# Pool and TensorE reordering around the S5 layer: rotation-table building split around the second norm, and S5 input matmuls issued ahead of output matmuls

A Trainium2 kernel in raw Bass, reviewed for correctness before it was run.

## The reference

~~~python
import math
import jax, jax.numpy as jnp
from jax import lax
import numpy as np
D_MODEL = 2048
BATCH = 1
SEQ = 256
DEPTH = 2
CHUNK = 64
EPS = 1e-6
D_MIX = D_MODEL
D_LRU = D_MIX // 2
LRU_BLOCKS = 16
LRU_BLOCK = D_LRU // LRU_BLOCKS
CONV_WIDTH = 4
LRU_C = 8.0
HEAD_DIM = 64
N_Q_HEADS = (D_MIX - D_LRU) // HEAD_DIM
N_KV_HEADS = 2
Q_PER_KV = N_Q_HEADS // N_KV_HEADS
Q_DIM = N_Q_HEADS * HEAD_DIM
KV_DIM = N_KV_HEADS * HEAD_DIM
IN_COLS = 2 * D_LRU + Q_DIM + 2 * KV_DIM
WINDOW = 128
WINDOW_CHUNKS = WINDOW // CHUNK
S5_GROUP = 16
S5_GROUPS = D_MODEL // S5_GROUP
S5_STATE = 64
D_FF = 4 * D_MODEL
N_EVEN = (DEPTH + 1) // 2
N_ODD = DEPTH // 2
NEG_INF = -1e30
kernel_name = "hybrid_rglru_swa_sink_s5_trunk"
def rmsnorm(x, g):
    xf = x.astype(jnp.float32)
    y = xf * lax.rsqrt(jnp.mean(xf * xf, axis=-1, keepdims=True) + EPS) * g.astype(jnp.float32)
    return y.astype(x.dtype)
def _linear_combine(c1, c2):
    a1, b1 = c1
    a2, b2 = c2
    return a1 * a2, a2 * b1 + b2
def causal_depthwise_conv(x, w, b):
    L = x.shape[1]
    xp = jnp.pad(x, ((0, 0), (CONV_WIDTH - 1, 0), (0, 0)))
    y = b + xp[:, 0:L] * w[0]
    for k in range(1, CONV_WIDTH):
        y = y + xp[:, k:k + L] * w[k]
    return y
def rg_lru(x, w_a, b_a, w_x, b_x, lam):
    B_, L, _ = x.shape
    xf = x.astype(jnp.float32)
    xb = xf.reshape(B_, L, LRU_BLOCKS, LRU_BLOCK)
    r = jax.nn.sigmoid(jnp.einsum('blhi,hij->blhj', xb, w_a.astype(jnp.float32)).reshape(B_, L, D_LRU)
                       + b_a.astype(jnp.float32))
    i = jax.nn.sigmoid(jnp.einsum('blhi,hij->blhj', xb, w_x.astype(jnp.float32)).reshape(B_, L, D_LRU)
                       + b_x.astype(jnp.float32))
    log_a = -LRU_C * r * jax.nn.softplus(-lam.astype(jnp.float32))
    a = jnp.exp(log_a)
    u = jnp.sqrt(-jnp.expm1(2.0 * log_a)) * (i * xf)
    _, h = lax.associative_scan(_linear_combine, (a, u), axis=1)
    return h
def swa_sink_attention(q, k, v, q_gain, k_gain, sinks):
    B_, L = q.shape[:2]
    n_chunks = L // CHUNK
    q = rmsnorm(q.astype(jnp.float32), q_gain)
    k = rmsnorm(k.astype(jnp.float32), k_gain)
    v = v.astype(jnp.float32)
    qc = q.reshape(B_, n_chunks, CHUNK, N_KV_HEADS, Q_PER_KV, HEAD_DIM)
    def band(t):
        t = t.reshape(B_, n_chunks, CHUNK, N_KV_HEADS, HEAD_DIM)
        tp = jnp.pad(t, ((0, 0), (WINDOW_CHUNKS - 1, 0), (0, 0), (0, 0), (0, 0)))
        return jnp.concatenate([tp[:, s:s + n_chunks] for s in range(WINDOW_CHUNKS)], axis=2)
    kb, vb = band(k), band(v)
    chunk_idx = jnp.arange(n_chunks)[:, None]
    key_slot = jnp.arange(WINDOW_CHUNKS * CHUNK)[None, :] // CHUNK
    valid = chunk_idx >= (WINDOW_CHUNKS - 1 - key_slot)
    scores = jnp.einsum('bnqkgd,bnjkd->bnkgqj', qc, kb) * (HEAD_DIM ** -0.5)
    scores = jnp.where(valid[None, :, None, None, None, :], scores, NEG_INF)
    sink = sinks.astype(jnp.float32).reshape(N_KV_HEADS, Q_PER_KV)[None, None, :, :, None, None]
    m = jnp.maximum(jnp.max(scores, axis=-1, keepdims=True), sink)
    p = jnp.exp(scores - m)
    denom = jnp.sum(p, axis=-1, keepdims=True) + jnp.exp(sink - m)
    o = jnp.einsum('bnkgqj,bnjkd->bnqkgd', p / denom, vb)
    return o.reshape(B_, L, Q_DIM)
def s5_grouped(u, lam_re, lam_im, log_step, b_re, b_im, c_re, c_im, d_skip):
    B_, L, _ = u.shape
    uf = u.astype(jnp.float32).reshape(B_, L, S5_GROUPS, S5_GROUP)
    lam = lax.complex(lam_re.astype(jnp.float32), lam_im.astype(jnp.float32))
    step = jnp.exp(log_step.astype(jnp.float32))[:, None]
    lam_bar = jnp.exp(lam * step)
    b = lax.complex(b_re.astype(jnp.float32), b_im.astype(jnp.float32))
    b_bar = ((lam_bar - 1.0) / lam)[:, :, None] * b
    bu = jnp.einsum('blgh,gph->blgp', uf.astype(jnp.complex64), b_bar)
    a = jnp.broadcast_to(lam_bar, bu.shape)
    _, h = lax.associative_scan(_linear_combine, (a, bu), axis=1)
    c = lax.complex(c_re.astype(jnp.float32), c_im.astype(jnp.float32))
    y = jnp.real(jnp.einsum('blgp,ghp->blgh', h, c)) \
        + d_skip.astype(jnp.float32).reshape(S5_GROUPS, S5_GROUP) * uf
    return y.reshape(B_, L, D_MODEL)
def setup_inputs(seed: int = 0) -> dict:
    key = jax.random.key(seed)
    ks = jax.random.split(key, 32)
    f32 = jnp.float32
    nrm = lambda k, shape, s: jax.random.normal(k, shape, f32) * s
    x = jax.random.normal(ks[0], (BATCH, SEQ, D_MODEL), f32)
    mix_norm_e = 1.0 + nrm(ks[1], (N_EVEN, D_MODEL), 0.02)
    w_in_e = nrm(ks[2], (N_EVEN, D_MODEL, IN_COLS), D_MODEL ** -0.5)
    conv_w = nrm(ks[3], (N_EVEN, CONV_WIDTH, D_LRU), CONV_WIDTH ** -0.5)
    conv_b = nrm(ks[4], (N_EVEN, D_LRU), 0.01)
    lru_wa = nrm(ks[5], (N_EVEN, LRU_BLOCKS, LRU_BLOCK, LRU_BLOCK), LRU_BLOCK ** -0.5)
    lru_ba = nrm(ks[6], (N_EVEN, D_LRU), 0.01)
    lru_wx = nrm(ks[7], (N_EVEN, LRU_BLOCKS, LRU_BLOCK, LRU_BLOCK), LRU_BLOCK ** -0.5)
    lru_bx = nrm(ks[8], (N_EVEN, D_LRU), 0.01)
    a_pow = jax.random.uniform(ks[9], (N_EVEN, D_LRU), f32, 0.9, 0.999)
    s = a_pow ** (1.0 / LRU_C)
    lru_lambda = jnp.log(s) - jnp.log1p(-s)
    q_gain = 1.0 + nrm(ks[10], (N_EVEN, HEAD_DIM), 0.02)
    k_gain = 1.0 + nrm(ks[11], (N_EVEN, HEAD_DIM), 0.02)
    sinks = nrm(ks[12], (N_EVEN, N_Q_HEADS), 0.5)
    w_out_e = nrm(ks[13], (N_EVEN, D_MIX, D_MODEL), D_MIX ** -0.5)
    mix_norm_o = 1.0 + nrm(ks[14], (N_ODD, D_MODEL), 0.02)
    n_idx = jnp.broadcast_to(jnp.arange(S5_STATE, dtype=f32), (N_ODD, S5_GROUPS, S5_STATE))
    s5_lam_re = -0.5 + nrm(ks[15], (N_ODD, S5_GROUPS, S5_STATE), 0.01)
    s5_lam_im = jnp.pi * n_idx + nrm(ks[16], (N_ODD, S5_GROUPS, S5_STATE), 0.01)
    s5_log_step = jax.random.uniform(ks[17], (N_ODD, S5_GROUPS), f32, math.log(1e-3), math.log(1e-1))
    s5_b_re = nrm(ks[18], (N_ODD, S5_GROUPS, S5_STATE, S5_GROUP), (2 * S5_GROUP) ** -0.5)
    s5_b_im = nrm(ks[19], (N_ODD, S5_GROUPS, S5_STATE, S5_GROUP), (2 * S5_GROUP) ** -0.5)
    s5_c_re = nrm(ks[20], (N_ODD, S5_GROUPS, S5_GROUP, S5_STATE), 0.5)
    s5_c_im = nrm(ks[21], (N_ODD, S5_GROUPS, S5_GROUP, S5_STATE), 0.5)
    s5_d = nrm(ks[22], (N_ODD, D_MODEL), 1.0)
    w_glu = nrm(ks[23], (N_ODD, D_MODEL, 2 * D_MODEL), D_MODEL ** -0.5)
    ffn_norm = 1.0 + nrm(ks[24], (DEPTH, D_MODEL), 0.02)
    w_up = nrm(ks[25], (DEPTH, D_MODEL, D_FF), D_MODEL ** -0.5)
    w_down = nrm(ks[26], (DEPTH, D_FF, D_MODEL), D_FF ** -0.5)
    return {"x": x, "mix_norm_e": mix_norm_e, "w_in_e": w_in_e, "conv_w": conv_w, "conv_b": conv_b,
            "lru_wa": lru_wa, "lru_ba": lru_ba, "lru_wx": lru_wx, "lru_bx": lru_bx,
            "lru_lambda": lru_lambda, "q_gain": q_gain, "k_gain": k_gain, "sinks": sinks,
            "w_out_e": w_out_e, "mix_norm_o": mix_norm_o, "s5_lam_re": s5_lam_re,
            "s5_lam_im": s5_lam_im, "s5_log_step": s5_log_step, "s5_b_re": s5_b_re,
            "s5_b_im": s5_b_im, "s5_c_re": s5_c_re, "s5_c_im": s5_c_im, "s5_d": s5_d,
            "w_glu": w_glu, "ffn_norm": ffn_norm, "w_up": w_up, "w_down": w_down}
def reference(x, mix_norm_e, w_in_e, conv_w, conv_b, lru_wa, lru_ba, lru_wx, lru_bx, lru_lambda,
              q_gain, k_gain, sinks, w_out_e, mix_norm_o, s5_lam_re, s5_lam_im, s5_log_step,
              s5_b_re, s5_b_im, s5_c_re, s5_c_im, s5_d, w_glu, ffn_norm, w_up, w_down):
    B_, L, _ = x.shape
    split_at = [D_LRU, 2 * D_LRU, 2 * D_LRU + Q_DIM, 2 * D_LRU + Q_DIM + KV_DIM]
    for layer in range(DEPTH):
        j = layer // 2
        if layer % 2 == 0:
            h = rmsnorm(x, mix_norm_e[j])
            proj = h @ w_in_e[j]
            x_br, gate_br, q, k, v = jnp.split(proj, split_at, axis=-1)
            x_br = causal_depthwise_conv(x_br, conv_w[j], conv_b[j])
            y_lru = rg_lru(x_br, lru_wa[j], lru_ba[j], lru_wx[j], lru_bx[j], lru_lambda[j]) \
                * jax.nn.gelu(gate_br.astype(jnp.float32))
            y_att = swa_sink_attention(q.reshape(B_, L, N_Q_HEADS, HEAD_DIM),
                                       k.reshape(B_, L, N_KV_HEADS, HEAD_DIM),
                                       v.reshape(B_, L, N_KV_HEADS, HEAD_DIM),
                                       q_gain[j], k_gain[j], sinks[j])
            mixed = jnp.concatenate([y_lru, y_att], axis=-1).astype(x.dtype)
            x = x + mixed @ w_out_e[j]
        else:
            h = rmsnorm(x, mix_norm_o[j])
            y = s5_grouped(h, s5_lam_re[j], s5_lam_im[j], s5_log_step[j], s5_b_re[j], s5_b_im[j],
                           s5_c_re[j], s5_c_im[j], s5_d[j])
            g = jax.nn.gelu(y).astype(x.dtype) @ w_glu[j]
            val, gate = jnp.split(g, 2, axis=-1)
            x = x + val * jax.nn.sigmoid(gate)
        h = rmsnorm(x, ffn_norm[layer])
        x = x + jnp.square(jax.nn.relu(h @ w_up[layer])) @ w_down[layer]
    return x
_drawn_inputs = setup_inputs
def setup_inputs(seed=0):
    import zlib
    import numpy as np
    out = dict(_drawn_inputs(seed))
    spreads = {}
    factors = {'mix_norm_e': 6.058,
     'conv_b': 8.342,
     'lru_ba': 48.781,
     'lru_bx': 46.082,
     'q_gain': 8.0,
     'k_gain': 8.0,
     'sinks': 8.0,
     'mix_norm_o': 184.435,
     's5_lam_re': 200.0,
     'ffn_norm': 8.0}
    for name, (base, spread) in spreads.items():
        noise = np.random.default_rng([zlib.crc32(name.encode()), seed]).standard_normal(out[name].shape)
        drawn = base * np.exp(spread * noise) if base else spread * noise
        out[name] = __import__('jax').numpy.asarray(drawn.astype(out[name].dtype))
    for name, factor in factors.items():
        out[name] = (out[name] * factor).astype(out[name].dtype)
    return out
~~~

## The kernel before

This version passed the check below.

Parts that the change does not touch are left out, as marked.

~~~python
from contextlib import ExitStack, contextmanager
import math
import concourse.bass as bass
from concourse import mybir
F32 = mybir.dt.float32
F32R = mybir.dt.float32r
ACT = mybir.ActivationFunctionType
ALU = mybir.AluOpType
AX = mybir.AxisListType
P = 128
D = 2048
L = 256
KC = D // P
EPS = 1e-6
DL = D // 2
LC = DL // P
NKV = 2
HD = 64
CH = 64
NCH = L // CH
QKV0 = 2 * DL
LRU_C = 8.0
FF = 4 * D
QTR = FF // D
UK = 4
NU = KC // UK
TW = 2 * P
NT = 64
TPC = 4
SH = 16
TROW = 2 * TPC * L + 2 * TPC * SH
TWO_PI_INV = 1.0 / (2.0 * math.pi)
MAGIC = 1.5 * 2.0 ** 23
PI_HI = 6.28125
PI_MID = 0.0019350051879882812
PI_LO = 2.0 * math.pi - PI_HI - PI_MID
PI_CLAMP = 3.1415925
P_Q = 0
P_KV = P_Q + 4
P_XB = P_KV + 1
P_GT = P_XB + 4
P_OUT = P_GT + 4
P_MLP0 = P_OUT + 8
P_GLU = P_MLP0 + 16 * QTR
P_MLP1 = P_GLU + 16
P_END = P_MLP1 + 16 * QTR
G_MIX0, G_MIX1, G_FF0, G_FF1, C_D, C_CW, C_CB = 0, 16, 32, 48, 64, 80, 112
N_PCOL = 120
C_BA, C_BX, C_LAM, C_QG, C_KG = 0, 8, 16, 24, 25
N_PCOL2 = 26
N_PAR = 21
class Tally:
# ... lines 53 to 55 left out
    def value(self):
        return self.start + self.count
    def skip(self, n):
        self.count += n
        self.seen += n
    def inc(self, ins):
        ins.then_inc(self.sem, 1)
        self.skip(1)
    def wait(self, eng, n=1):
        self.skip(n)
        eng.wait_ge(self.sem, self.value)
    def again(self, eng):
        eng.wait_ge(self.sem, self.value)
@contextmanager
def trips(eng, n, *per_trip):
    entry = [t.value for t, _ in per_trip]
    seen = [t.seen for t, _ in per_trip]
    with eng.Fori(0, n) as i:
        for (t, k), at in zip(per_trip, entry):
            t.start, t.count = at + i * k, 0
# ... lines 76 to 80 left out
def trunk_kernel(nc, x, mix_norm_e, w_in_e, conv_w, conv_b, lru_wa, lru_ba, lru_wx, lru_bx, lru_lambda,
# ... lines 82 to 85 left out
    with ctx:
        def sb(name, shape, dt=F32, on=ctx):
            return on.enter_context(nc.sbuf_tensor(name, shape, dt))
        def sem(name):
            return ctx.enter_context(nc.semaphore(name))
        tab_d = nc.dram_tensor("s5_tables", (KC, P, 2 * TPC * L), F32, kind="Internal").ap()
        bbar_d = nc.dram_tensor("s5_bbar", (KC, P, 2 * TPC * SH), F32, kind="Internal").ap()
        xT = sb("xT", [P, KC, L])
        with ExitStack() as o:
            xc = sb("xc", [P, LC, L], on=o)
            lr = sb("lr", [P, LC, L], on=o)
            li = sb("li", [P, LC, L], on=o)
            lt = sb("lt", [P, LC, L], on=o)
        with ExitStack() as o:
            qv = sb("qv", [P, LC + 1, L], on=o)
            qr = sb("qr", [P, LC + 1, L], on=o)
            qt = sb("qt", [P, LC + 1, L], on=o)
        with ExitStack() as o:
            tab = sb("tab", [P, 2, 2, TPC, L], on=o)
            bch = sb("bch", [P, KC, 2 * TPC * SH], on=o)
            craw = sb("craw", [P, 2, KC, HD], on=o)
        A1 = sb("A1", [P, KC, 2 * L], F32R)
        with ExitStack() as o:
            braw = sb("braw", [P, 2, NT, SH], on=o)
            btmp = sb("btmp", [P, 2, NT, SH], on=o)
# ... lines 111 to 119 left out
        Wl = sb("Wl", [P, NU, UK, TW], F32R)
        with ExitStack() as o:
            xin = sb("xin", [P, 2, D], on=o)
        with ExitStack() as o:
            ab = sb("ab", [P, 2, 2, 2, L], on=o)
            zb = sb("zb", [P, 2, 2, L], on=o)
# ... lines 126 to 162 left out
        ps = ctx.enter_context(nc.psum_tensor("ps", [P, 4, 512], F32))
        px = ctx.enter_context(nc.psum_tensor("px", [P, 4, 512], F32))
# ... lines 165 to 214 left out
        def gain(col):
            return pcol[:, bass.ds(col, 1)]
        def double_pairs(eng, n_pairs, body, *per_pair, first=0, last=0):
            for j in range(first):
                body(j, j % 2)
            mid = (n_pairs - first - last) // 2
            if mid:
                with trips(eng, mid, *per_pair) as i:
                    body(i * 2 + first, 0)
                    body(i * 2 + (first + 1), 1)
            for j in range(n_pairs - last, n_pairs):
                body(j, j % 2)
        @block.sync
        def _(sp):
            for i in range(2):
                sp.dma_start(xin[:, i, :], x[0, i * P:(i + 1) * P, :]).then_inc(x_loaded[i], 16)
            def load_pair(g, wide, row0, col0):
                for s in range(NU):
                    if not (isinstance(g, int) and g == 0):
                        sp.wait_ge(lo_split, (g - 1) * NU + (s + 1))
                    src = wide[bass.ds(row0 + s * UK * P, UK * P), bass.ds(col0, TW)]
                    sp.dma_start(raw[:, s], src.rearrange("(c p) n -> p c n", p=P)).then_inc(landed[s], 16)
            def load_mlp(g0, layer):
                with sp.Fori(0, QTR) as q:
                    with sp.Fori(0, 8) as j:
                        load_pair(q * 16 + j + g0, w_up[layer], 0, q * D + j * TW)
                    with sp.Fori(0, 8) as j:
                        load_pair(q * 16 + j + (g0 + 8), w_down[layer], q * D, j * TW)
            load_pair(0, w_in, 0, QKV0)
            with sp.Fori(1, 5) as j:
                load_pair(j + P_Q, w_in, 0, j * TW + QKV0)
            with sp.Fori(0, 8) as j:
                load_pair(j + P_XB, w_in, 0, j * TW)
            with sp.Fori(0, 8) as j:
                load_pair(j + P_OUT, w_out, 0, j * TW)
            load_mlp(P_MLP0, 0)
# ... lines 251 to 263 left out
            for c in range(2):
                load_tables(c, c)
            with sp.Fori(1, KC // 2) as i:
                for b in range(2):
                    load_tables(i * 2 + b, b)
            with sp.Fori(1, 8) as j:
                for h in range(2):
                    load_pair(j * 2 + (h + P_GLU), w_gl, 0, j * TW + h * D)
            load_mlp(P_MLP1, 1)
            with sp.Fori(0, KC // 2) as i:
                sp.wait_ge(out_c, i + 1)
                sp.dma_start(out[0].rearrange("(a p) d -> p a d", p=P)[:, :, bass.ds(i * TW, TW)],
# ... lines 276 to 279 left out
        def _(pe):
# ... lines 281 to 289 left out
            for g in range(2):
                mm(row[64 * g:64 * g + 64, 274:274 + NT], ones[0:1, 0:64], steps[:, g], start=True, stop=True)
                last = mm(row[64 * g:64 * g + 64, 274 + NT:274 + NT + LC], ones[0:1, 0:64], snk[:, g],
                          start=True, stop=True)
            last.then_inc(par_t, 1)
            for i in range(2):
# ... lines 296 to 304 left out
            def pair(g, d, A, ready=None, base=0, per_unit=0):
                b = 2 * d
                if not (isinstance(g, int) and g < 2):
                    pe.wait_ge(pair_read, g - 1)
                for s in range(NU):
# ... lines 310 to 327 left out
            def channel_sum(n):
                pe.wait_ge(squared, 8 * n)
                mm(px[:, 3, 0:L], ones[:, :], ss[:, 0], start=True, stop=False)
                mm(px[:, 3, 0:L], ones[:, :], ss[:, 1], start=False, stop=True).then_inc(rms_sum, 1)
            def phase(g0, n, A, **ready):
                def body(j, d):
# ... lines 334 to 345 left out
            for i in range(LC + 1):
                last = mm(px[:, i // 2, (i % 2) * L:(i % 2) * L + L] if i < LC else ps[:, 0, 0:L],
                          hones[:, :], qt[:, i, :], start=True, stop=True)
            last.then_inc(qk_sum, 1)
            for w in range(3):
# ... lines 351 to 354 left out
            def scores(i):
                if i >= 2:
                    pe.wait_ge(expd, i - 1)
                for n in range(NCH):
                    for h in range(2):
# ... lines 360 to 362 left out
                        last = mm(px[half, i % 2, n * P:n * P + nk], qT[half, i, n * CH:n * CH + CH],
                                  kd[half, i // 4, k0:k0 + nk], start=True, stop=True)
                last.then_inc(scored, 1)
            scores(0)
            for i in range(LC):
# ... lines 368 to 376 left out
                pe.wait_ge(p_copied, i + 1)
                pe.wait_ge(v_ready, 1)
                if i >= 1:
                    pe.wait_ge(a2_ready, i)
                for n in range(NCH):
                    for h in range(2):
                        nk = P if n else CH
                        last = mm(px[64 * h:64 * h + 64, 3, n * CH:n * CH + CH],
                                  vw[0:nk, max(n - 1, 0), 64 * (i // 4):64 * (i // 4) + 64],
                                  pt[0:nk, i % 2, n, 64 * h:64 * h + 64], start=True, stop=True)
                last.then_inc(att_o, 1)
            pe.wait_ge(wax_loaded, 64)
            for c in range(LC):
                pe.wait_ge(conv_done, c + 1)
                if c >= 2:
                    pe.wait_ge(gates_sg, c - 1)
                for k in range(2):
                    last = mm(px[:, c % 2, k * L:k * L + L], wax[:, k, c, :], xc[:, c, :], start=True, stop=True)
                last.then_inc(gates_mm, 1)
            if stop < 2:
                return
            phase(P_OUT, 8, A2, ready=a2_ready, base=KC)
            def mlp(g0, a1_at, a1_unit, a2_at, norm):
                def up(j, d, q=0, quarter0=True):
                    pair(q * 16 + j + g0, (g0 + d) % 2, A1, a1_ready, a1_at, a1_unit)
                    if quarter0 and isinstance(j, int) and j == 0:
                        channel_sum(norm)
                def down(j, d, q=0):
                    pair(q * 16 + j + (g0 + 8), (g0 + d) % 2, A2, a2_ready, q * 8 + a2_at, 2)
                double_pairs(pe, 8, up, first=2)
                double_pairs(pe, 8, down)
                with pe.Fori(1, QTR) as q:
                    double_pairs(pe, 8, lambda j, d: up(j, d, q, False))
                    double_pairs(pe, 8, lambda j, d: down(j, d, q))
            mlp(P_MLP0, 8, 2, 16, 2)
            if stop < 3:
                return
            channel_sum(3)
            pe.wait_ge(pair_read, P_GLU)
            def s5_prepare(c, b):
                pe.wait_ge(s5_mask, c + 1)
                for k in range(2):
                    nc.tensor.transpose(px[:, 2, k * P:k * P + P],
                                        bx[:, b, k].rearrange("p j g h -> p (j g h)"), ident[:, :])
                for k in range(2):
                    last = nc.tensor.transpose(px[:, 2, (2 + k) * P:(3 + k) * P], cx[:, b, k], ident[:, :])
                last.then_inc(s5_tr, 1)
            def s5_in(t, c, b, tl):
                if not isinstance(t, int) or t >= 2:
                    pe.wait_ge(s5_rot, t - 1)
                if tl == 0:
                    pe.wait_ge(s5_neg, c + 1)
                    pe.wait_ge(u_ready, c + 1)
                rows = slice(32 * tl, 32 * tl + 32)
                for k in range(2):
                    last = mm(px[:, tl % 2, k * L:k * L + L], lhs5[rows, b, k, :], uc[rows, b, :],
                              start=True, stop=True)
                last.then_inc(s5_bu, 1)
            def s5_out(t, b, tl):
                pe.wait_ge(s5_cs, t + 1)
                pe.wait_ge(s5_sn, t + 1)
                own = slice(32 * tl, 32 * tl + 32)
                y, d = ps[own, b, 0:L], tl % 2
                mm(y, lhs5[:, b, 2, own], cdb[:, d, 0, 0], start=True, stop=False)
                mm(y, ncim[:, b, 1, own], cdb[:, d, 0, 1], start=False, stop=False)
                mm(y, ncim[:, b, 0, own], cdb[:, d, 1, 1], start=False, stop=False)
                mm(y, ncim[:, b, 1, own], cdb[:, d, 1, 0], start=False, stop=True).then_inc(s5_y, 1)
            def s5_trip(i, more):
                for tl in range(2 * TPC):
                    t, c, b = i * (2 * TPC) + tl, i * 2 + tl // TPC, tl // TPC
                    if tl % TPC == 0 and (not isinstance(c, int) or c >= 2):
                        pe.wait_ge(s5_yf, c - 1)
                    s5_out(t, b, tl % TPC)
                    if tl % TPC == 1 and (b == 0 or more):
                        s5_prepare(c + 1, 1 - b)
                    n = tl + 2
                    if n < 2 * TPC or more:
                        s5_in(t + 2, i * 2 + n // TPC, (n // TPC) % 2, n % TPC)
            s5_prepare(0, 0)
            for tl in range(2):
                s5_in(tl, 0, 0, tl)
            s5_trip(0, True)
            with pe.Fori(1, KC // 2 - 1) as i:
                s5_trip(i, True)
            s5_trip(KC // 2 - 1, False)
            if stop < 4:
                return
            phase(P_GLU, 16, A2, ready=a2_ready, base=48, per_unit=4)
            mlp(P_MLP1, 16, 2, 64, 4)
            for i in range(KC // 2):
                pe.wait_ge(x_final, 73 + i)
                if i >= 2:
                    pe.wait_ge(out_c, i - 1)
                for a in range(2):
                    for c in range(2):
                        last = nc.tensor.transpose(px[:, i % 2, (2 * a + c) * P:(2 * a + c + 1) * P],
                                                   xT[:, 2 * i + c, a * P:a * P + P], ident[:, :])
                last.then_inc(out_t, 1)
        @block.scalar
        def _(act):
            fn = nc.scalar.activation
            def rows(col, src, n):
                act.dma_start(prow[col:col + n, :], src.rearrange("(c p) -> c p", p=P)).then_inc(par_loaded, 16)
            def rows2(col, src, n):
                act.dma_start(prow2[col:col + n, :], src.rearrange("(c p) -> c p", p=P)).then_inc(par_loaded, 16)
            rows(G_MIX0, mix_norm_e[0], KC)
            rows(G_MIX1, mix_norm_o[0], KC)
            rows(G_FF0, ffn_norm[0], KC)
            rows(G_FF1, ffn_norm[1], KC)
            rows(C_D, s5_d[0], KC)
            for k in range(4):
                rows(C_CW + k * LC, conv_w[0, k], LC)
            rows(C_CB, conv_b[0], LC)
            rows2(C_BA, lru_ba[0], LC)
            rows2(C_BX, lru_bx[0], LC)
            rows2(C_LAM, lru_lambda[0], LC)
            for col, src in ((C_QG, q_gain), (C_KG, k_gain)):
                for h in range(2):
                    act.dma_start(prow2[col:col + 1, h * HD:h * HD + HD], src).then_inc(par_loaded, 16)
            act.dma_start(lrow[0:NT, :], s5_lam_re[0].rearrange("(j g) p -> j (g p)", g=2)).then_inc(par_loaded, 16)
            act.dma_start(lrow[NT:P, :], s5_lam_im[0].rearrange("(j g) p -> j (g p)", g=2)).then_inc(par_loaded, 16)
            act.dma_start(srow[0:1, 0:2 * NT], s5_log_step).then_inc(par_loaded, 16)
            act.dma_start(srow[0:1, 2 * NT:], sinks).then_inc(par_loaded, 16)
            for k, s5_b in enumerate((s5_b_re, s5_b_im)):
                act.dma_start(braw[:, k], s5_b[0].rearrange("(j g) p h -> (g p) j h", g=2)).then_inc(b_loaded, 16)
            act.wait_ge(zeroed, 1)
            for k, w in enumerate((lru_wa, lru_wx)):
                for h in range(2):
                    half = slice(64 * h, 64 * h + 64)
                    act.dma_start(wax[half, k, :, half],
                                  w[0].rearrange("(c h) i j -> h i c j", h=2)[h]).then_inc(wax_loaded, 16)
            hi = Tally(op_hi)
            xf = Tally(x_final)
            hid = Tally(hid_ready)
            var = Tally(rms_var)
            root = Tally(rms_root)
            gate = Tally(gated)
            act.preload_act_table(ACT.Copy)
            act.wait_ge(par_ready, 1)
            for i in range(KC // 2):
                act.wait_ge(xt_done, i + 1)
                src = px[:, i % 3, :].rearrange("p (c t) -> p c t", c=2)
                fn(xT[:, 2 * i:2 * i + 2, :], src, ACT.Copy)
                for c in range(2):
                    last = fn(A1[:, 2 * i + c, 0:L], src[:, c], ACT.Copy, scale=gain(G_MIX0 + 2 * i + c))
                hi.inc(last)
            def split(g, s):
                act.wait_ge(landed[s], (g + 1) * 16)
                if not (isinstance(g, int) and g == 0):
                    act.wait_ge(unit_done, (g - 1) * NU + (s + 1))
                fn(Wh[:, s], raw[:, s], ACT.Copy).then_inc(hi_split, 1)
            def pair(g, d, nxt=True, before=None):
                if nxt:
                    for s in range(NU):
# ... lines 531 to 538 left out
            def operand_from_x(j, col):
                xf.wait(act)
                for c in range(2):
                    last = fn(A1[:, bass.ds(j * 2 + c, 1), 0:L], xT[:, bass.ds(j * 2 + c, 1), :], ACT.Copy,
# ... lines 543 to 605 left out
            def out_pair(j, d):
                pair(j + P_OUT, (P_OUT + d) % 2)
                operand_from_x(j, G_FF0)
            double_pairs(act, 8, out_pair, (hi, 2), (xf, 2))
            def mlp(g0, last_gain, final):
                def up(j, d, q=0, quarter0=True):
                    pair(q * 16 + j + g0, (g0 + d) % 2,
                         before=rms if quarter0 and isinstance(j, int) and j == 0 else None)
                    hid.wait(act)
                    c = (g0 + d) % 2
                    hi.inc(fn(A2[:, bass.ds(j * 2, 2), 0:L], cross[:, c], ACT.Copy))
                def down(j, d, q=0, nxt=True):
                    pair(q * 16 + j + (g0 + 8), (g0 + d) % 2, nxt=nxt)
                double_pairs(act, 8, up, (hi, 2), (hid, 2), first=2)
                double_pairs(act, 8, down)
                with trips(act, QTR - 2, (hi, 8), (hid, 8)) as q:
                    double_pairs(act, 8, lambda j, d: up(j, d, q + 1, False), (hi, 2), (hid, 2))
                    double_pairs(act, 8, lambda j, d: down(j, d, q + 1))
                double_pairs(act, 8, lambda j, d: up(j, d, QTR - 1, False), (hi, 2), (hid, 2))
                xf.skip(8 * (QTR - 1))
                if not final:
                    double_pairs(act, 8, lambda j, d: down(j, d, QTR - 1))
                    xf.skip(8)
                else:
                    double_pairs(act, 8, lambda j, d: down(j, d, QTR - 1, nxt=not (isinstance(j, int) and j == 7)),
                                 last=2)
            mlp(P_MLP0, G_MIX1, False)
# ... lines 633 to 638 left out
            def s5_masks(c, b):
                if not isinstance(c, int) or c >= 2:
                    act.wait_ge(s5_tr, c - 1)
                for g in range(2):
# ... lines 643 to 662 left out
            s5_masks(1, 1)
            def s5_chunk(c, b, gelu=True, more=2):
                if more >= 1:
                    s5_stationary(c + 1, 1 - b)
                if gelu:
                    s5_gelu(c - 1, 1 - b)
                if more >= 2:
                    s5_masks(c + 2, b)
            s5_chunk(0, 0, gelu=False)
            s5_chunk(1, 1)
            with trips(act, KC // 2 - 2, (hi, 2)) as i:
                s5_chunk(i * 2 + 2, 0)
                s5_chunk(i * 2 + 3, 1)
            s5_chunk(KC - 2, 0, more=1)
            s5_chunk(KC - 1, 1, more=0)
            s5_gelu(KC - 1, 1)
            if stop < 4:
                return
            act.preload_act_table(ACT.Sigmoid)
            def glu(j, d):
                c = (P_GLU + d) % 2
                pair(j + P_GLU, c)
                if d == 1:
                    act.wait_ge(pair_read, j + (P_GLU + 1))
                    gate.inc(fn(cross[:, c], cross[:, c], ACT.Sigmoid))
                    xf.wait(act)
                    for k in range(2):
                        last = fn(A1[:, bass.ds(j + (k - 1), 1), 0:L], xT[:, bass.ds(j + (k - 1), 1), :], ACT.Copy,
                                  scale=gain(j + (G_FF1 + k - 1)))
                    hi.inc(last)
            double_pairs(act, 16, glu, (hi, 1), (xf, 1), (gate, 1))
            mlp(P_MLP1, None, True)
            for i in range(KC // 2):
                act.wait_ge(out_t, i + 1)
# ... lines 697 to 699 left out
        def _(dve):
            tt, ts, stt = nc.vector.tensor_tensor, nc.vector.tensor_scalar, nc.vector.scalar_tensor_tensor
            seq = Tally(dve_seq)
            hi = Tally(op_hi)
            sums = Tally(rms_sum)
            root = Tally(rms_root)
            gate = Tally(gated)
            def link(ins):
                seq.inc(ins)
                seq.again(dve)
            dve.wait_ge(par_t, 1)
            row = px[:, 3]
# ... lines 712 to 733 left out
            W = [s5w[:, k, :] for k in range(20)]
# ... lines 735 to 753 left out
            S = [ls[:, k, :] for k in range(6)]
# ... lines 755 to 813 left out
            rs2 = rs[:, :].unsqueeze(1).to_broadcast([P, 2, L])
            def pair(g, d, nxt=True, before=None):
                if nxt:
                    for s in range(NU):
# ... lines 818 to 841 left out
            double_pairs(dve, 4, lambda j, d: projection(j + P_XB, (P_XB + d) % 2,
                                                         xb[:, bass.ds(j * 2, 2), 3:3 + L]), (seq, 2))
            double_pairs(dve, 4, lambda j, d: projection(j + P_GT, (P_GT + d) % 2,
                                                         gT[:, bass.ds(j * 2, 2), :]), (seq, 2))
            if stop < 1:
                return
# ... lines 848 to 920 left out
            def mlp(g0, final):
                def up(j, d, q=0, quarter0=True):
                    c = (g0 + d) % 2
                    pair(q * 16 + j + g0, c, before=rms if quarter0 and isinstance(j, int) and j == 0 else None)
                    link(tt(cross[:, c], cross[:, c], rs2, ALU.mult))
                    stt(cross[:, c], cross[:, c], 0.0, cross[:, c], ALU.max, ALU.mult).then_inc(hid_ready, 1)
                    hi.wait(dve)
                    k = bass.ds(j * 2, 2)
                    tt(A2[:, k, L:2 * L], cross[:, c], A2[:, k, 0:L].bitcast(F32), ALU.subtract).then_inc(a2_ready, 1)
                def down(j, d, q=0, nxt=True):
                    c = (g0 + d) % 2
                    pair(q * 16 + j + (g0 + 8), c, nxt=nxt)
                    residual(j, c)
                double_pairs(dve, 8, up, (hi, 2), (seq, 2), first=2)
                double_pairs(dve, 8, down)
                with trips(dve, QTR - 2, (hi, 8), (seq, 8)) as q:
                    double_pairs(dve, 8, lambda j, d: up(j, d, q + 1, False), (hi, 2), (seq, 2))
                    double_pairs(dve, 8, lambda j, d: down(j, d, q + 1))
                double_pairs(dve, 8, lambda j, d: up(j, d, QTR - 1, False), (hi, 2), (seq, 2))
                double_pairs(dve, 8, lambda j, d: down(j, d, QTR - 1,
                                                       nxt=not (final and isinstance(j, int) and j == 7)), last=2)
            mlp(P_MLP0, False)
            if stop < 3:
                return
            rms()
            def s5_u(c, b):
                k = bass.ds(c, 1)
                if not isinstance(c, int) or c >= 2:
                    dve.wait_ge(s5_yf, c - 1)
                stt(uc[:, b:b + 1], xT[:, k, :], gain(c + G_MIX1), rs[:, :].unsqueeze(1), ALU.mult, ALU.mult)\
# ... lines 951 to 953 left out
            def s5_scan(t, tl, b):
                d = tl % 2
                dve.wait_ge(s5_z, t + 1)
                if not (isinstance(t, int) and t < 2):
                    dve.wait_ge(s5_sn, t - 1)
                for k in range(2):
# ... lines 960 to 962 left out
                dve.wait_ge(s5_g, t + 1)
                if not (isinstance(t, int) and t < 2):
                    dve.wait_ge(s5_y, t - 1)
                tt(cdb[:, d, 0], gb[:, d], comps(tab[:, b, 0, tl % TPC]), ALU.mult).then_inc(s5_cs, 1)
# ... lines 967 to 969 left out
            def s5_lo(c, b):
                hi.wait(dve)
                k = bass.ds(c, 1)
                tt(A2[:, k, L:2 * L], yb[:, b:b + 1], A2[:, k, 0:L].bitcast(F32), ALU.subtract).then_inc(a2_ready, 1)
            def s5_trip(i, first=False, more=True):
                for tl in range(2 * TPC):
                    t, b = i * (2 * TPC) + tl, tl // TPC
                    c = i * 2 + b
                    if tl + 1 < 2 * TPC:
                        s5_rotate_at(t + 1, tl + 1, i, (tl + 1) // TPC)
                    elif more:
                        s5_rotate_at(t + 1, 0, i + 1, 0)
                    if tl % TPC == 1:
                        if not (first and b == 0):
                            s5_finish(c - 1, 1 - b)
                        if b == 0 or more:
                            s5_u(c + 1, 1 - b)
                    if tl % TPC == 2 and not (first and b == 0):
                        s5_lo(c - 1, 1 - b)
                    s5_scan(t, tl, b)
            def s5_rotate_at(t, tl, i, b):
# ... lines 991 to 993 left out
                dve.wait_ge(s5_bu, t + 1)
                if not (isinstance(t, int) and t < 2):
                    dve.wait_ge(s5_z, t - 1)
                bu = px[:, d, :].rearrange("p (k t) -> p k t", k=2)
# ... lines 998 to 1001 left out
            s5_rotate_at(0, 0, 0, 0)
            s5_trip(0, first=True)
            with trips(dve, KC // 2 - 2, (hi, 2)) as i:
                s5_trip(i + 1)
            s5_trip(KC // 2 - 1, more=False)
            s5_finish(KC - 1, 1)
            s5_lo(KC - 1, 1)
            if stop < 4:
                return
            def glu(j, d):
                c = (P_GLU + d) % 2
                pair(j + P_GLU, c)
                if d == 1:
                    gate.wait(dve)
                    link(tt(cross[:, c], cross[:, c], cross[:, 1 - c], ALU.mult))
                    xs = xT[:, bass.ds(j - 1, 2), :]
                    tt(xs, xs, cross[:, c], ALU.add).then_inc(x_final, 1)
                    operand_from_x(j - 1, G_FF1)
            double_pairs(dve, 16, glu, (hi, 1), (seq, 1), (gate, 1))
            mlp(P_MLP1, True)
        @block.gpsimd
        def _(pool):
            tt = nc.gpsimd.tensor_tensor
            seq = Tally(pool_seq)
            xf = Tally(x_final)
            def link(ins):
                seq.inc(ins)
                seq.again(pool)
            link(nc.gpsimd.memset(ident[:, :], 0.0))
            link(nc.gpsimd.memset(ones[:, :], 1.0))
            link(nc.gpsimd.memset(hones[:, :], 0.0))
            link(nc.gpsimd.memset(hones[0:64, 0:64], 1.0))
            link(nc.gpsimd.memset(hones[64:P, 64:P], 1.0))
            nc.gpsimd.affine_select(out=ident[:, :], in_=ident[:, :], compare_op=ALU.not_equal, fill=1.0, base=0,
                                    pattern=[[-1, P]], channel_multiplier=1).then_inc(consts, 1)
            nc.gpsimd.memset(wax[:, :, :, :], 0.0).then_inc(zeroed, 1)
            def zero_squares():
                link(nc.gpsimd.memset(ss[:, :, :], 0.0))
            sqd = Tally(squared)
            def add_squares(xs):
                sqd.again(pool) if not (isinstance(sqd.value, int) and sqd.value == 0) else None
                link(tt(sq[:, :, :], xs, xs, ALU.mult))
                sqd.inc(tt(ss[:, :, :], ss[:, :, :], sq[:, :, :], ALU.add))
            zero_squares()
            for i in range(KC // 2):
                pool.wait_ge(op_hi, i + 1)
                add_squares(xT[:, 2 * i:2 * i + 2, :])
            pool.wait_ge(s5_small, 1)
            pool.wait_ge(b_loaded, 32)
            cr = s5w[:, 17, :].unsqueeze(2).to_broadcast([P, NT, SH])
            ci = s5w[:, 18, :].unsqueeze(2).to_broadcast([P, NT, SH])
            for k, (u, v, op) in enumerate(((cr, ci, ALU.subtract), (ci, cr, ALU.add))):
                link(tt(btmp[:, 0], braw[:, 0], u, ALU.mult))
                link(tt(btmp[:, 1], braw[:, 1], v, ALU.mult))
                t = btmp.rearrange("p k (c j) h -> p k c j h", c=KC)
                link(tt(bbar[:, :, k], t[:, 0], t[:, 1], op))
            pool.dma_start(bbar_d.rearrange("c p f -> p c f"), bbar.rearrange("p c k j h -> p c (k j h)"))\
                .then_inc(bbar_stored, 16)
            def tables(i, stored):
                if stored:
                    pool.wait_ge(tab_stored, i * 16)
                link(nc.gpsimd.tensor_copy(ctab[:, :, :, 0], rot1[:, :, bass.ds(i * 2, 2)]))
                n = 1
                while n < L:
                    a, b = ttmp[:, 0, :, :, 0:n], ttmp[:, 1, :, :, 0:n]
                    turn = [ctab[:, k, :, n - 1:n].unsqueeze(1).to_broadcast([P, 2, 2, n]) for k in range(2)]
                    link(tt(a, ctab[:, :, :, 0:n], turn[0], ALU.mult))
                    link(tt(b, ctab[:, :, :, 0:n], turn[1], ALU.mult))
                    link(tt(ctab[:, 0, :, n:2 * n], a[:, 0], b[:, 1], ALU.subtract))
                    link(tt(ctab[:, 1, :, n:2 * n], a[:, 1], b[:, 0], ALU.add))
                    n *= 2
            def store(c, h):
                pool.dma_start(tab_d[bass.ds(c, 1)].rearrange("o p (k j t) -> p (o k) j t", k=2, j=TPC)
                               [:, :, 2 * h:2 * h + 2, :], ctab[:, :, :, :]).then_inc(tab_stored, 16)
            STEPS = 1 + 4 * 8
            for h in range(2):
                tables(h, h > 0)
                store(0, h)
            with trips(pool, KC - 1, (seq, 2 * STEPS)) as c:
                for h in range(2):
                    tables(c * 2 + (h + 2), True)
                    store(c + 1, h)
            def norm_squares(count, skip):
                pool.wait_ge(rms_sum, count - 1)
                xf.skip(skip)
                zero_squares()
                with trips(pool, KC // 2, (xf, 1), (seq, 1), (sqd, 1)) as i:
                    xf.wait(pool)
                    add_squares(xT[:, bass.ds(i * 2, 2), :])
            norm_squares(2, 0)
            nc.gpsimd.memset(bx[:, :, :, :, :, :], 0.0).then_inc(bx_zero, 1)
            norm_squares(3, 8 * (QTR - 1))
            if stop < 3:
                return
            def s5_z_of(t, tl):
                d = tl % 2
                pool.wait_ge(s5_rot, t + 1)
                if not (isinstance(t, int) and t < 2):
                    pool.wait_ge(s5_g, t - 1)
                tt(zb[:, d, 0], ab[:, d, 0, 0], ab[:, d, 1, 1], ALU.add)
                tt(zb[:, d, 1], ab[:, d, 0, 1], ab[:, d, 1, 0], ALU.subtract).then_inc(s5_z, 1)
            def s5_sin(t, tl, b):
                d = tl % 2
                pool.wait_ge(s5_g, t + 1)
                if not (isinstance(t, int) and t < 2):
                    pool.wait_ge(s5_y, t - 1)
                tt(cdb[:, d, 1], gb[:, d], tab[:, b, 1, tl % TPC].unsqueeze(1).to_broadcast([P, 2, L]), ALU.mult)\
                    .then_inc(s5_sn, 1)
            def s5_trip(i, more=True):
                for tl in range(2 * TPC):
                    t = i * (2 * TPC) + tl
                    if tl + 1 < 2 * TPC or more:
                        s5_z_of(t + 1, tl + 1)
                    s5_sin(t, tl, tl // TPC)
            s5_z_of(0, 0)
            s5_trip(0)
            with pool.Fori(1, KC // 2 - 1) as i:
                s5_trip(i)
            s5_trip(KC // 2 - 1, more=False)
            if stop < 4:
                return
            norm_squares(4, 0)
_INS = ["x", "mix_norm_e", "w_in_e", "conv_w", "conv_b", "lru_wa", "lru_ba", "lru_wx", "lru_bx", "lru_lambda",
        "q_gain", "k_gain", "sinks", "w_out_e", "mix_norm_o", "s5_lam_re", "s5_lam_im", "s5_log_step",
        "s5_b_re", "s5_b_im", "s5_c_re", "s5_c_im", "s5_d", "w_glu", "ffn_norm", "w_up", "w_down"]
_OUTS = [((1, L, D), "float32")]
def kernel(**inputs):
    import numpy as _np
    import concourse.bacc as _bacc
    from concourse import mybir as _mybir
    from concourse.bass_utils import run_bass_kernel_spmd as _run
    nc = _bacc.Bacc("TRN2", target_bir_lowering=False, num_devices=1)
    arrays, args = {}, []
    for name in _INS:
        a = _np.ascontiguousarray(inputs[name])
        arrays[f"in_{name}_dram"] = a
        args.append(nc.dram_tensor(f"in_{name}_dram", a.shape, _mybir.dt.from_np(a.dtype), kind="ExternalInput").ap())
    for i, (shape, dtype) in enumerate(_OUTS):
        dt = _mybir.dt.from_np(_np.dtype(dtype))
        args.append(nc.dram_tensor(f"out_{i}_dram", shape, dt, kind="ExternalOutput").ap())
    trunk_kernel(nc, *args)
    r = _run(nc, [arrays], core_ids=[0])
    got = tuple(r.results[0][f"out_{i}_dram"] for i in range(len(_OUTS)))
    return got[0]
~~~

## The change

The change takes the long S5 table build off the critical path of the first MLP's norm. Pool builds six of the sixteen table chunks early, does the squares for the second norm, and builds the other ten while MLP 0 keeps the other engines busy. In the S5 loop, TensorE issues the input matmuls for tile t+2 and the next chunk's transposes before it waits for tile t's output operands. TensorE then no longer sits behind the scan while work for the next tiles is ready.

~~~diff
--- before.py
+++ after.py
@@ -443,16 +443,16 @@
                 mm(y, ncim[:, b, 1, own], cdb[:, d, 1, 0], start=False, stop=True).then_inc(s5_y, 1)
             def s5_trip(i, more):
                 for tl in range(2 * TPC):
                     t, c, b = i * (2 * TPC) + tl, i * 2 + tl // TPC, tl // TPC
+                    n = tl + 2
+                    if n < 2 * TPC or more:
+                        s5_in(t + 2, i * 2 + n // TPC, (n // TPC) % 2, n % TPC)
+                    if tl % TPC == 1 and (b == 0 or more):
+                        s5_prepare(c + 1, 1 - b)
                     if tl % TPC == 0 and (not isinstance(c, int) or c >= 2):
                         pe.wait_ge(s5_yf, c - 1)
                     s5_out(t, b, tl % TPC)
-                    if tl % TPC == 1 and (b == 0 or more):
-                        s5_prepare(c + 1, 1 - b)
-                    n = tl + 2
-                    if n < 2 * TPC or more:
-                        s5_in(t + 2, i * 2 + n // TPC, (n // TPC) % 2, n % TPC)
             s5_prepare(0, 0)
             for tl in range(2):
                 s5_in(tl, 0, 0, tl)
             s5_trip(0, True)
@@ -1073,23 +1073,28 @@
             def store(c, h):
                 pool.dma_start(tab_d[bass.ds(c, 1)].rearrange("o p (k j t) -> p (o k) j t", k=2, j=TPC)
                                [:, :, 2 * h:2 * h + 2, :], ctab[:, :, :, :]).then_inc(tab_stored, 16)
             STEPS = 1 + 4 * 8
+            EARLY = 6
+            def table_chunks(first, n):
+                with trips(pool, n, (seq, 2 * STEPS)) as c:
+                    for h in range(2):
+                        tables(c * 2 + (2 * first + h), True)
+                        store(c + first, h)
             for h in range(2):
                 tables(h, h > 0)
                 store(0, h)
-            with trips(pool, KC - 1, (seq, 2 * STEPS)) as c:
-                for h in range(2):
-                    tables(c * 2 + (h + 2), True)
-                    store(c + 1, h)
+            table_chunks(1, EARLY - 1)
             def norm_squares(count, skip):
+                xf.skip(skip)
                 pool.wait_ge(rms_sum, count - 1)
                 xf.skip(skip)
                 zero_squares()
                 with trips(pool, KC // 2, (xf, 1), (seq, 1), (sqd, 1)) as i:
                     xf.wait(pool)
                     add_squares(xT[:, bass.ds(i * 2, 2), :])
             norm_squares(2, 0)
+            table_chunks(EARLY, KC - EARLY)
             nc.gpsimd.memset(bx[:, :, :, :, :, :], 0.0).then_inc(bx_zero, 1)
             norm_squares(3, 8 * (QTR - 1))
             if stop < 3:
                 return
~~~

## The check

The check is the build for the chip, then a run in the instruction-level simulator with its race detector on. The run must end, and the outputs must be finite and agree with the reference within bounds. The ways it can end:

A. it passes
B. a data race: two accesses to the same memory (SBUF, PSUM or DRAM) that nothing orders, a PSUM bank conflict among them
C. a semaphore race: a wait that different increments can meet, or an increment or clear that is not ordered with a wait and can change what the wait sees
D. deadlock or hang: instructions wait on each other for ever, whether the build finds the cycle, the simulator stops, or the run times out
E. NaN or inf turns up in an output or on the way
F. wrong values: finite, but they differ from the reference by more than the check allows
G. a read of memory that was never written or still holds another tile's data, or an access out of bounds
H. the build refuses the kernel: no space, an operand or instruction that the hardware rules do not allow, or a check of the builder such as low-precision accumulation
I. the chip stops the program with an error

## The review, before the run

**Semaphore counts on `x_final` (least trusted place).** Pool's `norm_squares` now runs `xf.skip(skip)` twice, once before `pool.wait_ge(rms_sum, count - 1)` and once after it. `Tally.skip` is additive (`self.count += n`), so the skip is applied twice.

- `norm_squares(2, 0)`: the skip is 0 both times. The waits are for 1..8, which are the eight increments of the out-projection. Unaffected.
- `norm_squares(3, 8 * (QTR - 1))`: `QTR = FF // D = 4`, so the skip is 24. With one skip the tally goes from 8 to 32 and the waits are 33..40, MLP 0's last quarter. With two it goes to 56 and the waits are 57..64.

How far can `x_final` get by then? The out phase gives 8 and MLP 0 gives 4 × 8 = 32, so 40. GLU then gives 8 (48) and MLP 1 gives 32 (80). PE's closing `pe.wait_ge(x_final, 73 + i)` confirms the total of 80. ACT's own tally also skips 24 and then 8 after MLP 0, reaching 40.

Increment 57 therefore belongs to MLP 1, and MLP 1 needs Pool:

- Pool waits for `x_final` ≥ 57 before it squares anything for norm 3, so `squared` stays at 16.
- PE's `channel_sum(3)` does `pe.wait_ge(squared, 8 * n)`, which is 24, and stops.
- DVE's `rms()` after MLP 0 needs the third `rms_sum`, which only that `channel_sum` gives.
- GLU and MLP 1 on DVE come after the S5 layer, which needs both that norm and Pool's `s5_z` and `s5_sn`.

The cycle is closed. No other increment of `x_final` before this point appears, and the counts of 40 and 80 leave no room for one. The visible part of `trips` takes `t.value` at entry, so the wrong base of 56 carries into the loop.

**Table split.** `table_chunks(1, 5)` covers chunks 1..5 and `table_chunks(6, 10)` covers 6..15. Indices `c * 2 + (2 * first + h)` run 2..11 and 12..31. The `tab_stored` wait of `i * 16` equals the number of stores already issued. Only one store is in flight and `ctab` is not rewritten until it lands. Each call links 1 + 4·8 = 33 = `STEPS`, so `(seq, 2 * STEPS)` is right. The `rot1` slice ends at 63. Safe.

**Memory overlays.** The allocations of `ctab`, `ttmp`, `rot1` and `bx` are not shown. Building tables during MLP 0 would race if they shared bytes with a buffer live there. SP's table loads come after MLP 0's weight loads, and their wait is also hidden. This is a small residual risk.

**`ss` and `sq`.** `zero_squares` still follows the `rms_sum` wait, so the previous sum has been read. Safe.

**PE order in S5.** `s5_in(t + 2)` writes `px[:, tl % 2]` after `pe.wait_ge(s5_rot, t - 1)` with t replaced by t+2, so tile t has been rotated out of that bank. DVE rotates t+1 before it scans t, so this wait does not depend on `s5_out(t)`.

At tl = 2, `s5_in` enters chunk c+1 and needs `s5_neg` and `u_ready` at c+2. `s5_u(c + 1)` ran on DVE at tl = 1, and `s5_prepare(c + 1)` is issued on PE at tl = 1. `s5_finish(c - 1)` needs only outputs from the previous chunk, which PE has already issued. No new cycle. `px[:, 2]` is still guarded by the `s5_mask` wait. Safe.

**PSUM groups.** `s5_out` keeps its four-matmul chain contiguous in `ps[own, b]`. The moved matmuls go to `px` banks 0..2, so no accumulation group is interrupted.

**Shapes, dtypes, numerics.** No operand or arithmetic changes. The build has no evident reason to refuse, since the extra `skip` is outside any `trips` block.

Chances: A 2%, B 4%, C 1%, D 90%, E 0.5%, F 1%, G 0.5%, H 1%, I 0%.

Forecast: D

## The result

The version deadlocked.

~~~text
DeadlockException: Deadlock detected!
simulate(): machine quiescent with 22 timeline(s) still parked — deadlock:
  core 0 I-2515: parked on DeviceAcquire { device: Engine { engine: PE, component: WAIT_STAGE }, role: OTHER, parts: DeviceParts { mask: 65535, mode: 0 } }
  core 0 I-2515: parked on SemWait { wait: SyncWait { sync_type: semaphore, id: 128, ant_name: Some("squared"), wait_mode: sem_ge_imm, wait_value: Some(24), wait_reg: None }, receive_overhead_ns: 29 }
  core 0 I-2516: parked on DeviceAcquire { device: Engine { engine: PE, component: WAIT_STAGE }, role: OTHER, parts: DeviceParts { mask: 65535, mode: 0 } }
  core 0 I-2518: parked on DeviceAcquire { device: Engine { engine: PE, component: WAIT_STAGE }, role: OTHER, parts: DeviceParts { mask: 65535, mode: 0 } }
  core 0 I-5097: parked on SemWait { wait: SyncWait { sync_type: semaphore, id: 130, ant_name: Some("rms_var"), wait_mode: sem_ge_imm, wait_value: Some(3), wait_reg: None }, receive_overhead_ns: 8 }
  core 0 I-5098: parked on DeviceAcquire { device: Engine { engine: Activation, component: WAIT_STAGE }, role: OTHER, parts: DeviceParts { mask: 65535, mode: 0 } }
  core 0 I-5100: parked on DeviceAcquire { device: Engine { engine: Activation, component: WAIT_STAGE }, role: OTHER, parts: DeviceParts { mask: 65535, mode: 0 } }
  core 0 I-7562: parked on SemWait { wait: SyncWait { sync_type: semaphore, id: 129, ant_name: Some("rms_sum"), wait_mode: sem_ge_imm, wait_value: Some(3), wait_reg: None }, receive_overhead_ns: 7 }
  core 0 I-7564: parked on DeviceAcquire { device: Engine { engine: DVE, component: WAIT_STAGE }, role: OTHER, parts: DeviceParts { mask: 65535, mode: 0 } }
  core 0 I-7566: parked on DeviceAcquire { device: Engine { engine: DVE, component: WAIT_STAGE }, role: OTHER, parts: DeviceParts { mask: 65535, mode: 0 } }
  core 0 I-7568: parked on DeviceAcquire { device: Engine { engine: DVE, component: WAIT_STAGE }, role: OTHER, parts: DeviceParts { mask: 65535, mode: 0 } }
  core 0 I-7570: parked on DeviceAcquire { device: Engine { engine: DVE, component: WAIT_STAGE }, role: OTHER, parts: DeviceParts { mask: 65535, mode: 0 } }
  core 0 I-7572: parked on DeviceAcquire { device: Engine { engine: DVE, component: WAIT_STAGE }, role: OTHER, parts: DeviceParts { mask: 65535, mode: 0 } }
  core 0 I-7574: parked on DeviceAcquire { device: Engine { engine: DVE, component: WAIT_STAGE }, role: OTHER, parts: DeviceParts { mask: 65535, mode: 0 } }
  core 0 I-7576: parked on DeviceAcquire { device: Engine { engine: DVE, component: WAIT_STAGE }, role: OTHER, parts: DeviceParts { mask: 65535, mode: 0 } }
[cut]
~~~

## The repair

A later version passed the same check. Against the failing version:

~~~diff
--- before.py
+++ after.py
@@ -1079,19 +1079,18 @@
                 with trips(pool, n, (seq, 2 * STEPS)) as c:
                     for h in range(2):
                         tables(c * 2 + (2 * first + h), True)
                         store(c + first, h)
             for h in range(2):
                 tables(h, h > 0)
                 store(0, h)
             table_chunks(1, EARLY - 1)
             def norm_squares(count, skip):
-                xf.skip(skip)
                 pool.wait_ge(rms_sum, count - 1)
                 xf.skip(skip)
                 zero_squares()
                 with trips(pool, KC // 2, (xf, 1), (seq, 1), (sqd, 1)) as i:
                     xf.wait(pool)
                     add_squares(xT[:, bass.ds(i * 2, 2), :])
             norm_squares(2, 0)
             table_chunks(EARLY, KC - EARLY)
             nc.gpsimd.memset(bx[:, :, :, :, :, :], 0.0).then_inc(bx_zero, 1)
~~~

## Why

**The fault.** The change put a second `xf.skip(skip)` at the top of `norm_squares` and kept the first one after `pool.wait_ge(rms_sum, count - 1)`. `Tally.skip` does `self.count += n`, so two calls advance the tally twice. The wait between them is on `rms_sum` and does not use `xf`.

**The arithmetic.** `QTR = FF // D` is 4.
- `norm_squares(2, 0)` skips nothing and waits for `x_final` at 1 to 8, the out-projection's increments.
- `norm_squares(3, 8 * (QTR - 1))` should add 24 once, go from 8 to 32 and wait for 33 to 40, MLP 0's last quarter.
- With two skips it goes to 56, and its first `xf.wait(pool)` asks for 57.

When MLP 0 ends, `x_final` stands at 8 + 4 × 8 = 40. GLU raises it to 48 and the first quarter of MLP 1 to 56. Increment 57 is thus the first of MLP 1's second quarter. PE's final `pe.wait_ge(x_final, 73 + i)`, which reaches 80, confirms this numbering.

**Who stands where.** In code order:
- Pool is in `norm_squares(3, ...)`, ahead of its S5 section.
- PE has finished `mlp(P_MLP0, 8, 2, 16, 2)` and is at `channel_sum(3)`.
- DVE has finished `mlp(P_MLP0, False)` and is at `rms()`. Its S5, GLU and MLP 1 work come later.

Pool waits for increment 57, which DVE gives in MLP 1. DVE cannot get there before `rms()` has its third `rms_sum`. PE gives that after `pe.wait_ge(squared, 8 * n)` with n = 3. Pool makes 8 increments of `squared` per norm, so `squared` is at 16 and needs Pool's third round.

**The message.** It shows three links. PE is parked on `squared` with `wait_value: Some(24)`, which is 8 × 3. There is a wait on `rms_sum` for 3, followed by DVE entries held at the wait stage; the line names no engine, and the code's order puts it on DVE. There is a wait on `rms_var` for 3, followed by Activation entries held at the wait stage. The other entries printed wait for an engine's wait stage.

**The repair.** It deletes only the first `xf.skip(skip)`. Pool's waits return to 33 to 40, which MLP 0 supplies, and `norm_squares(4, 0)` then waits for 41 to 48, which GLU supplies. This cures the fault: the wait names the increments whose data is about to be squared, and no check is relaxed.

**What had no part in it.** The repaired version keeps `EARLY`, both `table_chunks` calls and the reordered TensorE `s5_trip`, and passes the same check. Neither the table split nor the earlier `s5_in` and `s5_prepare` caused the hang.

**Not settled.** The output is cut, and no Pool wait on `x_final` is in the printed part. The value 57 and the state of 40 come from the code and not from the tool. The failing run never reached the S5 loop, so only the repaired run speaks for the reordering there.

## On a chip

It would hang on a chip as well: Pool's semaphore wait can be met only by work that itself depends on Pool, so no timing frees it. This rests on the code's counts and on the Trainium skill page "Debugging Trainium Hangs", which lists an unsatisfiable set of semaphore waits as a usual cause of a hang and describes the execute ending in a timeout. No chip run is shown.

## The review in hindsight

The review forecast D and was right, with the cause: the doubled `xf.skip(skip)`, of which the repair removed one. The deciding step was reading `Tally.skip` as additive and then putting numbers on both versions: "With one skip the tally goes from 8 to 32 and the waits are 33..40" against "With two it goes to 56 and the waits are 57..64". It then bounded what `x_final` can reach before Pool moves, checked the bound against PE's `73 + i`, and followed the chain through `squared` and `rms_sum` to the place where increment 57 is made.

Its predicted PE wait, `squared` at 24, is the value the tool printed. It also traced the two deliberate parts of the change, the table split and the S5 reordering, and called them safe. The repaired version keeps both and passes. The overlays it could not see were left as a small residual risk, which the same passing run does not bear out. No real flaw stands out.

## What to carry to other kernels

When a change moves or adds a call that advances a software count of a semaphore, recompute the absolute value of every later wait on that count. Compare each value with the number of increments that can happen before the waiter must proceed. A wait that is too high by a whole phase becomes a deadlock when that later phase needs the waiter. Another engine's literal wait on the same semaphore, such as `73 + i` here, is a good independent check of the numbering.
